# Cost-balanced placement of projection pieces in the attention steps, with the convolution and dt step numbers derived from that placement

A Trainium2 kernel in raw Bass, reviewed for correctness before it was run.

## The reference

~~~python
import jax, jax.numpy as jnp
from jax import lax
import numpy as np
D_MODEL = 1024
BATCH = 1
SEQ = 1024
DEPTH = 1
CHUNK = 64
Q_BLOCK = 128
PLE_DIM = 256
DEEPNORM_ALPHA = (2 * DEPTH) ** 0.25
DEEPNORM_BETA = (8 * DEPTH) ** -0.25
LN_EPS = 1e-5
RMS_EPS = 1e-6
MIX_WIDTH = D_MODEL
HEAD_DIM = 64
POOL_WIDTH = MIX_WIDTH // 4
POOL_GROUPS = 4
POOL_GROUP_DIM = POOL_WIDTH // POOL_GROUPS
POOL_WINDOWS = (2, 4, 8, 16)
SSD_WIDTH = 3 * MIX_WIDTH // 8
SSD_HEADS = SSD_WIDTH // HEAD_DIM
SSD_GROUPS = 2
SSD_STATE = 128
SSD_CONV = 4
SSD_XBC_WIDTH = SSD_WIDTH + 2 * SSD_GROUPS * SSD_STATE
SB_WIDTH = MIX_WIDTH - POOL_WIDTH - SSD_WIDTH
SB_HEADS = SB_WIDTH // HEAD_DIM
COL_POOL = 0
COL_Z = COL_POOL + POOL_WIDTH
COL_XBC = COL_Z + SSD_WIDTH
COL_DT = COL_XBC + SSD_XBC_WIDTH
COL_Q = COL_DT + SSD_HEADS
COL_K = COL_Q + SB_WIDTH
COL_V = COL_K + SB_WIDTH
IN_COLS = COL_V + SB_WIDTH
D_FF = ((8 * D_MODEL // 3 + 255) // 256) * 256
FFN_CONV = 3
kernel_name = 'hybrid_pool_ssd_stickbreak_deepnorm_trunk'
def layer_norm(x, g, b):
    xf = x.astype(jnp.float32)
    mu = jnp.mean(xf, axis=-1, keepdims=True)
    var = jnp.mean(jnp.square(xf - mu), axis=-1, keepdims=True)
    y = (xf - mu) * lax.rsqrt(var + LN_EPS)
    return (y * g + b).astype(x.dtype)
def causal_depthwise_conv(x, w, b):
    k = w.shape[0]
    s_ = x.shape[1]
    xp = jnp.pad(x, ((0, 0), (k - 1, 0), (0, 0)))
    out = b
    for j in range(k):
        out = out + xp[:, j:j + s_] * w[j]
    return out
def multiscale_pool(u, w_pool, scale):
    b_, s_, _ = u.shape
    ug = u.reshape(b_, s_, POOL_GROUPS, POOL_GROUP_DIM).astype(jnp.float32)
    cs = jnp.concatenate([jnp.zeros_like(ug[:, :1]), jnp.cumsum(ug, axis=1)], axis=1)
    t = jnp.arange(s_)[:, None]
    win = jnp.array(POOL_WINDOWS, dtype=jnp.int32)[None, :]
    lo = jnp.maximum(t + 1 - win, 0)
    lower = cs[:, lo, jnp.arange(POOL_GROUPS)[None, :]]
    count = (t + 1 - lo).astype(jnp.float32)
    pooled = (cs[:, 1:] - lower) / count[..., None] - ug
    mixed = jnp.einsum('bsgc,gcd->bsgd', pooled.astype(u.dtype), w_pool)
    return mixed.reshape(b_, s_, POOL_WIDTH) * scale
def ssd_chunked_scan(xs, dt, a, bm, cm):
    b_, s_, h_, p_ = xs.shape
    c_ = s_ // CHUNK
    r_ = h_ // SSD_GROUPS
    xdt = (xs.astype(jnp.float32) * dt[..., None]).reshape(b_, c_, CHUNK, SSD_GROUPS, r_, p_)
    adt = (dt * a).reshape(b_, c_, CHUNK, SSD_GROUPS, r_)
    a_cum = jnp.cumsum(jnp.moveaxis(adt, 2, -1), axis=-1)
    bc = bm.astype(jnp.float32).reshape(b_, c_, CHUNK, SSD_GROUPS, SSD_STATE)
    cc = cm.astype(jnp.float32).reshape(b_, c_, CHUNK, SSD_GROUPS, SSD_STATE)
    causal = jnp.tril(jnp.ones((CHUNK, CHUNK), dtype=bool))
    seg = a_cum[..., :, None] - a_cum[..., None, :]
    decay = jnp.where(causal, jnp.exp(jnp.where(causal, seg, 0.0)), 0.0)
    cb = jnp.einsum('bclgn,bcsgn->bcgls', cc, bc)
    y_diag = jnp.einsum('bcgrls,bcsgrp->bclgrp', cb[:, :, :, None] * decay, xdt)
    decay_to_end = jnp.exp(a_cum[..., -1:] - a_cum)
    states = jnp.einsum('bclgn,bcgrl,bclgrp->bcgrpn', bc, decay_to_end, xdt)
    chunk_decay = jnp.exp(a_cum[..., -1])
    def carry_state(h, inp):
        st, dec = inp
        return h * dec[..., None, None] + st, h
    h0 = jnp.zeros_like(states[:, 0])
    _, h_prev = lax.scan(carry_state, h0, (jnp.moveaxis(states, 1, 0), jnp.moveaxis(chunk_decay, 1, 0)))
    h_prev = jnp.moveaxis(h_prev, 0, 1)
    y_off = jnp.einsum('bclgn,bcgrpn,bcgrl->bclgrp', cc, h_prev, jnp.exp(a_cum))
    return (y_diag + y_off).reshape(b_, s_, h_, p_)
def ssd_mixer(z, xbc, dt_raw, conv_w, conv_b, dt_bias, a_log, d_skip, norm_w):
    b_, s_, _ = xbc.shape
    xbc = jax.nn.silu(causal_depthwise_conv(xbc, conv_w, conv_b))
    xs = xbc[..., :SSD_WIDTH].reshape(b_, s_, SSD_HEADS, HEAD_DIM)
    bm = xbc[..., SSD_WIDTH:SSD_WIDTH + SSD_GROUPS * SSD_STATE].reshape(b_, s_, SSD_GROUPS, SSD_STATE)
    cm = xbc[..., SSD_WIDTH + SSD_GROUPS * SSD_STATE:].reshape(b_, s_, SSD_GROUPS, SSD_STATE)
    dt = jax.nn.softplus((dt_raw + dt_bias).astype(jnp.float32))
    a = -jnp.exp(a_log.astype(jnp.float32))
    y = ssd_chunked_scan(xs, dt, a, bm, cm) + xs.astype(jnp.float32) * d_skip[:, None]
    hg = (y.reshape(b_, s_, SSD_WIDTH) * jax.nn.silu(z.astype(jnp.float32)))
    hg = hg.reshape(b_, s_, SSD_GROUPS, SSD_WIDTH // SSD_GROUPS)
    hg = hg * lax.rsqrt(jnp.mean(jnp.square(hg), axis=-1, keepdims=True) + RMS_EPS)
    return (hg.reshape(b_, s_, SSD_WIDTH) * norm_w).astype(xbc.dtype)
def stick_breaking_attention(q, k, v):
    b_, s_, h_, d_ = q.shape
    scale = d_ ** -0.5
    outs = []
    for start in range(0, s_, Q_BLOCK):
        end = start + Q_BLOCK
        z = jnp.einsum('bqhd,bkhd->bhqk', q[:, start:end], k[:, :end]).astype(jnp.float32) * scale
        t_idx = start + jnp.arange(Q_BLOCK)[:, None]
        s_idx = jnp.arange(end)[None, :]
        strict = s_idx < t_idx
        log_not = jnp.where(strict, jax.nn.log_sigmoid(-z), 0.0)
        tail = lax.cumsum(log_not, axis=3, reverse=True) - log_not
        weights = jnp.where(strict, jnp.exp(jax.nn.log_sigmoid(z) + tail), 0.0)
        outs.append(jnp.einsum('bhqk,bkhd->bqhd', weights.astype(v.dtype), v[:, :end]))
    return jnp.concatenate(outs, axis=1)
def conv_glu_ffn(x, w_up, conv_w, conv_b, w_down):
    up = causal_depthwise_conv(x @ w_up, conv_w, conv_b)
    gate, val = up[..., :D_FF], up[..., D_FF:]
    return (jax.nn.silu(gate) * val) @ w_down
def setup_inputs(seed: int = 0) -> dict:
    key = jax.random.key(seed)
    ks = jax.random.split(key, 26)
    def nrm(k, shape, scale):
        return jax.random.normal(k, shape, jnp.float32) * scale
    dt0 = jnp.exp(jax.random.uniform(ks[6], (DEPTH, SSD_HEADS), jnp.float32, np.log(1e-3), np.log(1e-1)))
    return {
        'x': nrm(ks[0], (BATCH, SEQ, D_MODEL), 1.0),
        'p': nrm(ks[1], (DEPTH, BATCH, SEQ, PLE_DIM), 1.0),
        'w_in': nrm(ks[2], (DEPTH, D_MODEL, IN_COLS), D_MODEL ** -0.5),
        'pool_w': nrm(ks[3], (DEPTH, POOL_GROUPS, POOL_GROUP_DIM, POOL_GROUP_DIM), POOL_GROUP_DIM ** -0.5),
        'pool_scale': 1.0 + nrm(ks[4], (DEPTH, POOL_WIDTH), 0.1),
        'ssd_conv_w': nrm(ks[5], (DEPTH, SSD_CONV, SSD_XBC_WIDTH), SSD_CONV ** -0.5),
        'ssd_conv_b': nrm(ks[7], (DEPTH, SSD_XBC_WIDTH), 0.01),
        'ssd_dt_bias': dt0 + jnp.log(-jnp.expm1(-dt0)),
        'ssd_a_log': jnp.log(jax.random.uniform(ks[8], (DEPTH, SSD_HEADS), jnp.float32, 1.0, 16.0)),
        'ssd_d': 1.0 + nrm(ks[9], (DEPTH, SSD_HEADS), 0.1),
        'ssd_norm_w': 1.0 + nrm(ks[10], (DEPTH, SSD_WIDTH), 0.05),
        'w_out': nrm(ks[11], (DEPTH, MIX_WIDTH, D_MODEL), MIX_WIDTH ** -0.5 * DEEPNORM_BETA),
        'ln1_g': 1.0 + nrm(ks[12], (DEPTH, D_MODEL), 0.05),
        'ln1_b': nrm(ks[13], (DEPTH, D_MODEL), 0.01),
        'ffn_w_up': nrm(ks[14], (DEPTH, D_MODEL, 2 * D_FF), D_MODEL ** -0.5),
        'ffn_conv_w': nrm(ks[15], (DEPTH, FFN_CONV, 2 * D_FF), FFN_CONV ** -0.5),
        'ffn_conv_b': nrm(ks[16], (DEPTH, 2 * D_FF), 0.01),
        'ffn_w_down': nrm(ks[17], (DEPTH, D_FF, D_MODEL), D_FF ** -0.5 * DEEPNORM_BETA),
        'ln2_g': 1.0 + nrm(ks[18], (DEPTH, D_MODEL), 0.05),
        'ln2_b': nrm(ks[19], (DEPTH, D_MODEL), 0.01),
        'ple_w_gate': nrm(ks[20], (DEPTH, D_MODEL, D_MODEL), D_MODEL ** -0.5),
        'ple_w_proj': nrm(ks[21], (DEPTH, PLE_DIM, D_MODEL), PLE_DIM ** -0.5 * DEEPNORM_BETA),
    }
def reference(x, p, w_in, pool_w, pool_scale, ssd_conv_w, ssd_conv_b, ssd_dt_bias, ssd_a_log, ssd_d,
              ssd_norm_w, w_out, ln1_g, ln1_b, ffn_w_up, ffn_conv_w, ffn_conv_b, ffn_w_down, ln2_g, ln2_b,
              ple_w_gate, ple_w_proj):
    b_, s_, _ = x.shape
    for i in range(DEPTH):
        h = x @ w_in[i]
        pool_out = multiscale_pool(h[..., COL_POOL:COL_Z], pool_w[i], pool_scale[i])
        ssd_out = ssd_mixer(h[..., COL_Z:COL_XBC], h[..., COL_XBC:COL_DT], h[..., COL_DT:COL_Q],
                            ssd_conv_w[i], ssd_conv_b[i], ssd_dt_bias[i], ssd_a_log[i], ssd_d[i], ssd_norm_w[i])
        q = h[..., COL_Q:COL_K].reshape(b_, s_, SB_HEADS, HEAD_DIM)
        k = h[..., COL_K:COL_V].reshape(b_, s_, SB_HEADS, HEAD_DIM)
        v = h[..., COL_V:IN_COLS].reshape(b_, s_, SB_HEADS, HEAD_DIM)
        sb_out = stick_breaking_attention(q, k, v).reshape(b_, s_, SB_WIDTH)
        mix = jnp.concatenate([pool_out.astype(x.dtype), ssd_out.astype(x.dtype), sb_out.astype(x.dtype)], axis=-1) @ w_out[i]
        x = layer_norm(DEEPNORM_ALPHA * x + mix, ln1_g[i], ln1_b[i])
        ffn = conv_glu_ffn(x, ffn_w_up[i], ffn_conv_w[i], ffn_conv_b[i], ffn_w_down[i])
        ple = jax.nn.sigmoid(x @ ple_w_gate[i]) * (p[i] @ ple_w_proj[i])
        x = layer_norm(DEEPNORM_ALPHA * x + ffn + ple, ln2_g[i], ln2_b[i])
    return x
_drawn_inputs = setup_inputs
def setup_inputs(seed=0):
    import zlib
    import numpy as np
    out = dict(_drawn_inputs(seed))
    spreads = {}
    factors = {'pool_scale': 2.836,
     'ssd_conv_b': 8.0,
     'ssd_d': 2.94,
     'ssd_norm_w': 3.986,
     'ln1_b': 5.434,
     'ffn_conv_b': 8.0,
     'ln2_b': 5.693}
    for name, (base, spread) in spreads.items():
        noise = np.random.default_rng([zlib.crc32(name.encode()), seed]).standard_normal(out[name].shape)
        drawn = base * np.exp(spread * noise) if base else spread * noise
        out[name] = __import__('jax').numpy.asarray(drawn.astype(out[name].dtype))
    for name, factor in factors.items():
        out[name] = (out[name] * factor).astype(out[name].dtype)
    return out
~~~

## The kernel before

This version passed the check below.

Parts that the change does not touch are left out, as marked.

~~~python
from contextlib import ExitStack
import numpy as np
import concourse.bass as bass
from concourse import mybir
F32 = mybir.dt.float32
F32R = mybir.dt.float32r
I32 = mybir.dt.int32
SIGN = -2 ** 31
ALU = mybir.AluOpType
ACT = mybir.ActivationFunctionType
P = 128
D = 1024
S = 1024
HALF = 512
KT = D // P
MT = S // P
HEAD = 64
POOL_W = 256
SSD_W = 384
SSD_HEADS = 6
STATE = 128
CONV = 4
FF = 2816
FF_TILES = FF // P
PER_CHUNK = 2
CHUNKS = FF_TILES // PER_CHUNK
FF_CONV = 3
PLE_TILES = 2
ALPHA = 2.0 ** 0.25
LN_EPS = 1e-5
RMS_EPS = 1e-6
SCALE = HEAD ** -0.5
PAIRS = 3
BIG = 3.0e38
NEG = -3.0e4
COL_Z = POOL_W
COL_XBC = COL_Z + SSD_W
COL_DT = COL_XBC + SSD_W + 4 * STATE
COL_Q = COL_DT + SSD_HEADS
COL_K = COL_Q + 384
COL_V = COL_K + 384
H_TILES = ["x0", "x1", "x2", "B0", "B1", "C0", "C1", "z0", "z1", "z2", "p0", "p1"]
WINDOWS = [["v1", "q1", "k1", "x0", "x1", "x2"], ["v2", "q2", "k2", "B0", "B1", "C0"],
           ["dt", "C1", "z0", "z1", "z2", "p0", "p1"]]
IN_TILES = ["v0", "q0", "k0"] + [t for w in WINDOWS for t in w]
IN_COLS = {"q": COL_Q, "k": COL_K, "v": COL_V, "x": COL_XBC, "B": COL_XBC + SSD_W,
           "C": COL_XBC + SSD_W + 2 * STATE, "z": COL_Z, "p": 0}
TURNED = ["v0", "v1", "v2", "dt"]
UNITS = [("in", 0), ("in", 1)] + [("x", i) for i in range(KT)] + [("in", i) for i in range(2, len(IN_TILES))]
OUT_ORDER = [5, 6, 7, 0, 1, 3, 2, 4]
UNITS += [("out", i) for i in OUT_ORDER] + [("gate", 0), ("gate", 1)] + [("p", i) for i in range(PLE_TILES)]
UNITS += [("proj", i) for i in range(PLE_TILES)] + [("gate", i) for i in range(2, KT)]
FFN0 = len(UNITS)
UNITS += [("up", i) for i in range(4)]
for _c in range(1, CHUNKS - 1):
    UNITS += [("up", 4 * _c), ("down", 2 * _c - 2), ("down", 2 * _c - 1)] + [("up", 4 * _c + i) for i in (1, 2, 3)]
UNITS += [("up", 4 * (CHUNKS - 1) + i) for i in range(4)] + [("down", i) for i in range(FF_TILES - 4, FF_TILES)]
UNIT = {u: n for n, u in enumerate(UNITS)}
RAWS = 2
RINGS = 3
RING_OF = {}
for _n, _u in enumerate(UNITS):
    if _u[0] in ("in", "gate", "up", "down") and _n < len(UNITS) - 2:
        RING_OF[_n] = len(RING_OF)
FFN_R0 = RING_OF[FFN0]
TABLES = ["ident", "ones", "tri_le", "mask_lt", "cap_lt", "cap_le", "neg_ge", "neg_lt",
          "pool_cnt", "rms_0", "rms_1", "rms_2", "from_first", "from_last"]
STEPS = [(g, qh, kb, hd) for g in range(PAIRS) for qh in range(2)
         for kb in range(4 * qh + 3, -1, -1) for hd in range(2)]
NSTEP = len(STEPS)
PER_PAIR = NSTEP // PAIRS
def first_col(n):
    _, qh, kb, _ = STEPS[n]
    return max(0, P * kb - HALF * qh)
def on_diagonal(n):
    _, qh, kb, _ = STEPS[n]
    return kb >= 4 * qh
def ple_item(kind, j):
    return (2 * j if j > 1 else j) + (0 if kind == "gate" else 1 if j > 1 else 2)
def raw_place(n):
    return n if n < UNIT[("x", 0)] else n - KT
def projection_plan():
    p = 0
    pro = []
    for name in ("v0", "q0", "k0"):
        for h in range(2):
            pro.append(("tile", name, h, p))
            p += 1
    for h in range(2):
        pro.append(("turn", 0, h, p))
        p += 1
    by_step = []
    for g, window in enumerate(WINDOWS):
        pieces = []
        for i, name in enumerate(window):
            for h in range(2):
                it = ("tile", name, h, p)
                p += 1
                pieces += [(it, 0, 2), (it, 1, 2)]
            if name == "z2":
                pieces.append((("sums", "sums", 0, p), 0, 1))
                p += 1
            if (name[0] == "q" and i == 1) or (name == "C1" and g == 2):
                for hh in range(2):
                    pieces.append((("turn", g + 1, hh, p), 0, 1))
                    p += 1
        for s in range(PER_PAIR):
            a, b = s * len(pieces) // PER_PAIR, (s + 1) * len(pieces) // PER_PAIR
            by_step.append(pieces[a:b])
    return pro, by_step
PROLOGUE, BY_STEP = projection_plan()
PLACE = {}
for _it in PROLOGUE + [x[0] for s in BY_STEP for x in s]:
    PLACE[(_it[1], _it[2]) if _it[0] != "turn" else ("turn%d" % _it[1], _it[2])] = _it[3]
DONE_AT = [[it for it, part, parts in s if part == parts - 1] for s in BY_STEP]
STARTS = {}
for _s, _ps in enumerate(BY_STEP):
    for _it, _part, _parts in _ps:
        if _it[0] == "tile" and _it[2] == 0 and _part == 0:
            STARTS[IN_TILES.index(_it[1])] = _s
SPLIT_AT = {}
for _r in range(5, len(IN_TILES)):
    SPLIT_AT.setdefault(STARTS[_r - 2] + 1, []).append(_r)
CONV_AT = [25, 30, 38, 42, 46, 50, 56]
TAPS_AT = [(26, 27, 28), (31, 33, 34), (39, 40, 41), (43, 44, 45), (47, 48, 50), (51, 53, 54), (58, 59, 61)]
DT_AT = 57
SUMS_AT = 2 + next(s for s, d in enumerate(DONE_AT) if any(it[0] == "sums" for it in d))
GAIN_ON_VECTOR = (3, 5, 6, 7)
LAST_UP = 2 * KT + 4 * CHUNKS - 1
BY_RING = {r: n for n, r in RING_OF.items()}
QK_ORDER = [(it[1], it[2]) for it in PROLOGUE + [i for d in DONE_AT for i in d]
            if it[0] == "tile" and it[1][0] in "qk"]
TASKS = ["xt0", "xt1", "bt0", "bt1", "xt2", "xt3", "st0", "st1", "st2", "st3", "cb0", "cb1", "cu0", "cu1",
         "cu2", "cu3", "yy0", "cu4", "cu5", "yy1", "po0", "po1", "yy2", "rm0", "sp0", "sp2"]
TAIL = TASKS.index("rm0")
def task_place(name):
    pairs = [t % 4 if t < TAIL else 2 + (t - TAIL) % 2 for t in range(len(TASKS))]
    t = TASKS.index(name)
    return pairs[t], pairs[:t].count(pairs[t])
DTN = MT * SSD_HEADS
PARAM_SIZES = {"conv_w": 28, "conv_b": 7, "pool_scale": 2, "pool_inv": 2, "ssd_d": 3, "norm_w": 3, "dt_bias": DTN,
               "a_log": DTN, "ln1_g": KT, "ln1_b": KT, "ff_w": 3 * 2 * FF_TILES, "ff_b": 2 * FF_TILES}
PARAMS, N_PARAMS = {}, 0
for _k, _n in PARAM_SIZES.items():
    PARAMS[_k] = N_PARAMS
    N_PARAMS += _n
def build(nc, ctx, a, out):
    kb = 1024
    top = [2 * kb]
    def put(name, shape, dt=F32, at=None):
        size = -(-4 * int(np.prod(shape[1:])) // 32) * 32
        if at is None:
            at = top[0]
            top[0] += size
        assert at + size <= 229368, (name, at, size)
        return nc.alloc_sbuf_tensor_at(name, shape, dt, offset=at)
    def sem(name):
        return ctx.enter_context(nc.semaphore(name))
    raw = put("raw", [P, RAWS, D])
    wh = put("w_hi", [P, RINGS, D], F32R)
    wl = put("w_lo", [P, RINGS, D], F32R)
    tab = put("tables", [P, len(TABLES), P])
    neg_ge = put("neg_ge_r", [P, P], F32R)
    neg_lt = put("neg_lt_r", [P, P], F32R)
    pool_w = put("pool_w", [P, 2, P])
    par = put("params", [P, N_PARAMS])
    sm = put("small", [P, 10, DTN])
    st = put("ln_stats", [P, MT, 16])
    x0 = top[0]
    xh = put("x_hi", [P, KT, S], F32R)
    xl = put("x_lo", [P, KT, S], F32R)
    mh = put("mix_hi", [P, KT, S], F32R, x0)
    ml = put("mix_lo", [P, KT, S], F32R, x0 + 32 * kb)
    xdt = put("x_dt", [P, MT, SSD_W], F32, x0 + 2 * 4 * kb)
    xw = put("x_weighted", [P, MT, SSD_W], F32, x0 + (32 + 2 * 4) * kb)
    pa = put("pool_a", [P, S], F32, x0 + 32 * kb)
    pb = put("pool_b", [P, S], F32, x0 + 36 * kb)
    slot0 = top[0]
    def over(name, shape, first, dt=F32, of=0):
        assert first + (4 * int(np.prod(shape[1:])) + of * kb) / (4 * kb) <= 28, name
        return put(name, shape, dt, slot0 + (4 * first + of) * kb)
    stage = over("x_stage", [P, KT, S], 0)
    ht = over("h_tiles", [P, len(H_TILES), S], 1)
    sets = [13, 7]
    qh = [over("q_hi%d" % i, [P, S], sets[i], F32R) for i in range(2)]
    ql = [over("q_lo%d" % i, [P, S], sets[i] + 1, F32R) for i in range(2)]
    kh = [over("k_hi%d" % i, [P, S], sets[i] + 2, F32R) for i in range(2)]
    kl = [over("k_lo%d" % i, [P, S], sets[i] + 3, F32R) for i in range(2)]
    vn = [over("v_nat%d" % i, [P, MT, P], sets[i] + 4) for i in range(2)]
    vt = over("v_t", [P, S], 12)
    zs = over("z_scaled", [P, 3, HALF], 18)
    sph = over("sp_hi", [P, 3, HALF], 18, F32R, 6)
    spl = over("sp_lo", [P, 3, HALF], 18, F32R, 12)
    na = over("abs_z", [P, 2, HALF], 18, F32, 18)
    u = over("weights", [P, 2, HALF], 18, F32, 22)
    sp = over("softplus", [P, HALF], 18, F32, 26)
    sb = over("sb_out", [P, PAIRS, S], 25)
    cv = over("conv", [P, 7, S], 0)
    bn = over("b_natural", [P, 2, MT, P], 13)
    hs = over("states", [P, MT, SSD_W], 15)
    cb = over("cb", [P, 2, S], 18)
    wt = [over("decayed%d" % i, [P, 2, S], (20, 25)[i]) for i in range(2)]
    ce = [over("c_scaled%d" % i, [P, 2, S], (22, 13)[i]) for i in range(2)]
    tmp = over("tmp", [P, S], 24)
    out_slots = {5: (25, 26), 6: (27, 13), 7: (14, 11), 0: (12, 15), 1: (16, 17), 2: (18, 19), 3: (20, 21),
                 4: (22, 23)}
    oh = [over("wo_hi%d" % k, [P, D], out_slots[k][0], F32R) for k in range(KT)]
    ol = [over("wo_lo%d" % k, [P, D], out_slots[k][1], F32R) for k in range(KT)]
    acc = over("acc", [P, KT, S], 0)
    yn = over("y_nat", [P, 2, D], 8)
    xn = over("x_nat", [P, D], 10)
    ph = over("p_hi", [P, PLE_TILES, S], 11, F32R)
    pl = over("p_lo", [P, PLE_TILES, S], 13, F32R)
    pwh = over("proj_hi", [P, PLE_TILES, D], 15, F32R)
    pwl = over("proj_lo", [P, PLE_TILES, D], 17, F32R)
    sig = over("sigmoid", [P, 2, S], 19)
    hh = over("h_hi", [P, PER_CHUNK, S], 11, F32R)
    hl = over("h_lo", [P, PER_CHUNK, S], 13, F32R)
    cf = over("conv_ff", [P, 2, S], 21)
    hf = over("h_ff", [P, S], 24)
    lng = over("ln2_gain", [P, D], 8)
    lnb = over("ln2_bias", [P, D], 9)
    on = over("o_norm", [P, 4, D], 24)
    h2h = over("last_h_hi", [P, PER_CHUNK, S], 15, F32R)
    h2l = over("last_h_lo", [P, PER_CHUNK, S], 17, F32R)
    last_w = [[over("last_w%d%d" % (i, j), [P, D], s_, F32R) for j, s_ in enumerate(at)]
              for i, at in enumerate(((10, 23), (19, 20)))]
    ps = ctx.enter_context(nc.psum_tensor("ps", [P, 8, HALF], F32))
    def two(i):
        return ps[:, 2 * i:2 * i + 2, :].rearrange("p b n -> p (b n)")
    def table(name):
        return tab[:, TABLES.index(name), :]
    def param(name, i=0, n=1):
        c = PARAMS[name] + i
        return par[:, c:c + n]
    const_in = sem("const_in")
    const_r = sem("const_r")
    x_raw = [sem("x_raw%d" % i) for i in range(KT)]
    raw_in = [sem("raw_in%d" % i) for i in range(RAWS)]
    hi_done = sem("hi_done")
    split_done = sem("split_done")
    barrier = sem("barrier")
    p_full = sem("p_full")
    p_free = [sem("p_free%d" % i) for i in range(2)]
    qk_hi = sem("qk_hi")
    z_full, zs_done = sem("z_full"), sem("zs_done")
    e_done, l_done, lo_done = sem("e_done"), sem("l_done"), sem("lo_done")
    tri_full, u_done, w_done, av_done = sem("tri_full"), sem("u_done"), sem("w_done"), sem("av_done")
    o_out = sem("o_out")
    dve_chain = sem("dve_chain")
    pool_chain = sem("pool_chain")
    dt_v = sem("dt_v")
    dt_a = sem("dt_a")
    tap_done, conv_done, silu_done = sem("tap_done"), sem("conv_done"), sem("silu_done")
    d_full = sem("d_full")
    d_free = [sem("d_free%d" % i) for i in range(4)]
    decay_done = sem("decay_done")
    arg_done, wexp_done, wt_done = sem("arg_done"), sem("wexp_done"), sem("wt_done")
    xdt_done = sem("xdt_done")
    xw_done = sem("xw_done")
    hg_done, sq_done, nrm_done = sem("hg_done"), sem("sq_done"), sem("nrm_done")
    var_done, sqrt_done = sem("var_done"), sem("sqrt_done")
    rms_done = sem("rms_done")
    mixh = sem("mix_hi_done")
    ssd_split = sem("ssd_split")
    sb_split = sem("sb_split")
    pool_sum = sem("pool_sum")
    pool_scaled = sem("pool_scaled")
    pooled = sem("pooled")
    x_in, y_full, y_read, v_eps, v_sqrt = sem("x_in"), sem("y_full"), sem("y_read"), sem("v_eps"), sem("v_sqrt")
    y_norm, t_full, x1_done, x1_split = sem("y_norm"), sem("t_full"), sem("x1_done"), sem("x1_split")
    u_full, u_free, sig_done = sem("u_full"), sem("u_free"), sem("sig_done")
    tap_ff, tap_mid, silu_ff, prod_mid, h_done = (
        sem("tap_ff"), sem("tap_mid"), sem("silu_ff"), sem("prod_mid"), sem("h_done"))
    dn_full, dn_added = sem("dn_full"), sem("dn_added")
    half_full, half_tap, half_mid, half_conv, half_done = (
        sem("half_full"), sem("half_tap"), sem("half_mid"), sem("half_conv"), sem("half_done"))
    ln_in, o_full, o_eps, o_sqrt, o_aff, o_nrm, o_gain, o_bias = (
        sem("ln_in"), sem("o_full"), sem("o_eps"), sem("o_sqrt"), sem("o_aff"), sem("o_nrm"), sem("o_gain"),
        sem("o_bias"))
    o_last = sem("o_last")
    stored = [sem("stored%d" % i) for i in range(4)]
    def meet(eng, k):
        eng.drain().then_inc(barrier, 1)
        eng.wait_ge(barrier, 4 * k)
    def wait_evacuated(eng, p):
        eng.wait_ge(p_free[p % 2], p // 2 + 1)
    def bank_of(p):
        return ps[:, p if p < 4 else p % 2, :]
    def unit_place(n, lo):
        kind, i = UNITS[n]
        if kind == "x":
            return (xl if lo else xh)[:, i, :]
        if kind == "out":
            return (ol if lo else oh)[i][:, :]
        if kind == "p":
            return (pl if lo else ph)[:, i, :]
        if kind == "proj":
            return (pwl if lo else pwh)[:, i, :]
        if n not in RING_OF:
            return last_w[n - (len(UNITS) - 2)][int(lo)][:, :]
        return (wl if lo else wh)[:, RING_OF[n] % RINGS, :]
    def wait_ring_free(eng, n, it=0):
        if n not in RING_OF or RING_OF[n] < RINGS:
            return
        kind, i = UNITS[BY_RING[RING_OF[n] - RINGS]]
        if kind == "in":
            eng.wait_ge(p_full, PLACE[(IN_TILES[i], 1)] + 1)
        elif kind == "gate":
            eng.wait_ge(u_full, ple_item("gate", i) + 1)
        elif kind == "up":
            eng.wait_ge(u_full, 2 * KT + i + 1 + 4 * it)
        else:
            eng.wait_ge(dn_full, 16 * (i // 2 + 1) + 16 * it)
    def unit_raw(n):
        return stage[:, UNITS[n][1], :] if UNITS[n][0] == "x" else raw[:, n % RAWS, :]
    def hi(n, it=0):
        if UNITS[n][0] == "x":
            nc.scalar.wait_ge(x_raw[UNITS[n][1]], 16)
        else:
            nc.scalar.wait_ge(raw_in[n % RAWS], 16 * (raw_place(n) // RAWS + 1) + 16 * 6 // RAWS * it)
# ... lines 322 to 333 left out
    def _(eng):
# ... lines 335 to 367 left out
        with eng.Fori(0, CHUNKS - 2) as it:
            for j in range(6):
# ... lines 370 to 373 left out
                eng.dma_start(raw[:, n % RAWS, :], src).then_inc(raw_in[n % RAWS], 16)
        for n in range(len(UNITS) - 8, len(UNITS)):
            load(n)
        for m in range(MT):
# ... lines 378 to 385 left out
    def _(eng):
        mm = nc.tensor.matmul
        def three(dst, w_hi, w_lo, x_hi, x_lo, first, last):
            mm(dst, w_hi, x_hi, start=first, stop=False)
            mm(dst, w_hi, x_lo, start=False, stop=False)
            return mm(dst, w_lo, x_hi, start=False, stop=last)
        def piece(it, part, parts):
            kind, name, h, p = it
            bank = bank_of(p)
            if part == 0 and p >= 4:
                wait_evacuated(eng, p - 2 if p >= 6 else p - 4)
            if kind == "tile":
                i = IN_TILES.index(name)
                n = UNIT[("in", i)]
                slot = RING_OF[n] % RINGS
                if part == 0 and h == 0:
                    eng.wait_ge(split_done, n + 1)
                for kt in range(part * KT // parts, (part + 1) * KT // parts):
                    c = slice(kt * P, (kt + 1) * P)
                    s_ = slice(h * HALF, (h + 1) * HALF)
                    if name == "dt":
                        mm(bank, wh[:, slot, c], xh[:, kt, s_], start=kt == 0, stop=False)
                        last = mm(bank, wh[:, slot, c], xl[:, kt, s_], start=False, stop=kt == KT - 1)
                    else:
                        last = three(bank, wh[:, slot, c], wl[:, slot, c], xh[:, kt, s_], xl[:, kt, s_],
                                     kt == 0, kt == KT - 1)
            elif kind == "turn":
                for hh_ in range(2):
                    wait_evacuated(eng, PLACE[(TURNED[name], hh_)])
# ... lines 415 to 417 left out
            else:
                eng.wait_ge(dt_v, 2)
                mm(bank[:, 0:DTN], table("tri_le"), sm[:, 5, :], start=True, stop=True)
                last = mm(bank[:, 64:64 + DTN], table("ones"), sm[:, 5, :], start=True, stop=True)
            if part == parts - 1:
                last.then_inc(p_full, 1)
        def z_scores(n):
            g, q_half, key, hd = STEPS[n]
            if n % PER_PAIR == 0:
                for name in ("q%d" % g, "k%d" % g):
                    for h in range(2):
# ... lines 429 to 432 left out
            kc = slice(key * P, (key + 1) * P)
            c0 = first_col(n)
            qc = slice(q_half * HALF + c0, (q_half + 1) * HALF)
            s_ = g % 2
            three(ps[:, 2 + n % 2, c0:], kh[s_][r, kc], kl[s_][r, kc], qh[s_][r, qc], ql[s_][r, qc],
                  True, True).then_inc(z_full, 1)
        def suffix(n):
            hd, c0 = STEPS[n][3], first_col(n)
            first = STEPS[n][2] == 4 * STEPS[n][1] + 3
            eng.wait_ge(lo_done, n + 1)
# ... lines 443 to 446 left out
        def rest_and_values(n):
            g, q_half, key, hd = STEPS[n]
            c0 = first_col(n)
            eng.wait_ge(u_done, n + 1)
            if key:
# ... lines 452 to 455 left out
            o = 2 * g + q_half
            if first and o >= 2:
                eng.wait_ge(o_out, o - 1)
            if first and q_half == 0:
                for h in range(2):
                    wait_evacuated(eng, PLACE[("turn%d" % g, h)])
            eng.wait_ge(w_done, n + 1)
            r = slice(HEAD * hd, HEAD * hd + HEAD)
# ... lines 464 to 475 left out
        for it in PROLOGUE[4:]:
            if it[0] == "turn":
                eng.wait_ge(const_in, 48)
                eng.wait_ge(const_r, 1)
            piece(it, 0, 1)
        for n in range(-2, NSTEP):
            if n >= 0:
                suffix(n)
            if n + 2 < NSTEP:
                z_scores(n + 2)
            for pc in (BY_STEP[0] if n == -1 else BY_STEP[n] if n > 0 else []):
# ... lines 487 to 490 left out
        def bank_pair(name):
            pair, before = task_place(name)
            if before and name[:2] == "sp":
                eng.wait_ge(var_done, 1)
            elif before:
                eng.wait_ge(d_free[pair], before)
            return two(pair)
        def turn(dst, src):
            return nc.tensor.transpose(dst, src, table("ident"))
        def evacuated(name):
            pair, before = task_place(name)
            eng.wait_ge(d_free[pair], before + 1)
        def out_rows(m, kts):
            if kts[0] == OUT_ORDER[0] and m < 2:
                pairs = [task_place(name) for name in TASKS]
                eng.wait_ge(d_free[m], max(b + 1 for q, b in pairs if q == m))
                eng.wait_ge(sb_split, 3)
            t = slice(m * P, (m + 1) * P)
# ... lines 509 to 519 left out
        for name in TASKS:
# ... lines 521 to 551 left out
            elif kind == "bt":
                for c in range(MT):
                    last = turn(dst[:, c * P:(c + 1) * P], cv[:, 3 + i, c * P:(c + 1) * P])
            elif kind == "cb":
                for c in range(MT):
                    t = slice(c * P, (c + 1) * P)
                    last = mm(dst[:, t], cv[:, 3 + i, t], cv[:, 5 + i, t], start=True, stop=True)
            elif kind == "xt":
                for c in range(2):
                    for j in range(3):
                        last = turn(dst[:, c * HALF + j * P:c * HALF + (j + 1) * P],
                                    cv[:, j, (2 * i + c) * P:(2 * i + c + 1) * P])
            elif kind == "st":
# ... lines 565 to 602 left out
        def back(m):
# ... lines 604 to 607 left out
            for kt in range(KT):
                last = turn(dst[:, kt * P:(kt + 1) * P], yn[:, m % 2, kt * P:(kt + 1) * P])
            last.then_inc(t_full, 1)
        for m in range(2, MT):
# ... lines 612 to 615 left out
        def column_tile(item, slot, n, it=0, halves=(0, 1)):
            eng.wait_ge(split_done, n + 1 + 6 * it)
            for h in halves:
                s_ = slice(h * HALF, (h + 1) * HALF)
                for kt in range(KT):
                    c = slice(kt * P, (kt + 1) * P)
                    last = three(two(item % 2)[:, s_], wh[:, slot, c], wl[:, slot, c], mh[:, kt, s_], ml[:, kt, s_],
                                 kt == 0, kt == KT - 1)
                if h == 0 and item == LAST_UP:
                    last.then_inc(half_full, 1)
            if 1 in halves:
# ... lines 627 to 665 left out
        def turn_back(m):
# ... lines 667 to 674 left out
            for kt in range(KT):
                last = turn(two(m % 2)[:, kt * P:(kt + 1) * P], acc[:, kt, m * P:(m + 1) * P])
            last.then_inc(o_full, 1)
        def down(n, d, it=0):
# ... lines 679 to 690 left out
        def last_down(n, d):
            def part(k, i):
                s_, c = slice(k // 8 * HALF, (k // 8 + 1) * HALF), slice(k % 8 * P, (k % 8 + 1) * P)
                h_, l_ = (hh, hl) if i < 2 else (h2h, h2l)
# ... lines 695 to 699 left out
            for k in range(4):
                eng.wait_ge(dn_added, d + k - 3)
                part(k, 0)
                part(k, 1)
            eng.wait_ge(split_done, n + 4)
            eng.wait_ge(half_done, 1)
            for k in range(16):
# ... lines 707 to 710 left out
                if k >= 4:
                    eng.wait_ge(dn_added, d + k - 3)
                    part(k, 0)
                    part(k, 1)
                part(k, 2)
                part(k, 3).then_inc(dn_full, 1)
        for t in range(4):
            up(t, FFN0 + t)
# ... lines 719 to 725 left out
        with eng.Fori(0, CHUNKS - 3) as it:
            chunk(2, n1 + 6, it)
        n = len(UNITS) - 8
        for t in range(4):
            up(4 * (CHUNKS - 1) + t, n + t)
# ... lines 731 to 734 left out
    def _(eng):
        act = nc.scalar.activation
        def evacuate(it):
            kind, name, h, p = it
            if kind == "sums" or (kind == "turn" and name == 3):
                return
            eng.wait_ge(p_full, p + 1)
            bank = bank_of(p)
            s_ = slice(h * HALF, (h + 1) * HALF)
            if kind == "turn":
                act(vn[name % 2][:, 4 * h:4 * h + 4, :].rearrange("p m n -> p (m n)"), bank,
                    ACT.Copy).then_inc(p_free[p % 2], 1)
            elif name in H_TILES:
                if name == "p1":
                    for hh_ in range(2):
                        wait_evacuated(eng, PLACE[("turn3", hh_)])
                act(ht[:, H_TILES.index(name), s_], bank, ACT.Copy).then_inc(p_free[p % 2], 1)
            elif name in TURNED:
                g = TURNED.index(name)
                if g:
                    for hh_ in range(2):
                        wait_evacuated(eng, PLACE[("turn%d" % (g - 1), hh_)])
                act(vt[:, s_], bank, ACT.Copy).then_inc(p_free[p % 2], 1)
            else:
# ... lines 759 to 771 left out
        for it in PROLOGUE[4:]:
            evacuate(it)
        for n in range(-2, NSTEP + 1):
            if 0 <= n + 1 < NSTEP:
                k, c0 = n + 1, first_col(n + 1)
                eng.wait_ge(zs_done, k + 1)
                act(na[:, k % 2, c0:], na[:, k % 2, c0:], ACT.Exp, scale=-1.0).then_inc(e_done, 1)
                eng.wait_ge(e_done, k + 1)
                act(na[:, k % 2, c0:], na[:, k % 2, c0:], ACT.Ln, bias=1.0).then_inc(l_done, 1)
            if 0 <= n < NSTEP:
                c0 = first_col(n)
                eng.wait_ge(u_done, n + 1)
                act(u[:, n % 2, c0:], u[:, n % 2, c0:], ACT.Exp).then_inc(w_done, 1)
            if 0 <= n + 2 < NSTEP:
                k, c0 = n + 2, first_col(n + 2)
                eng.wait_ge(z_full, k + 1)
                if k >= 3:
                    eng.wait_ge(u_done, k - 2)
                act(zs[:, k % 3, c0:], ps[:, 2 + k % 2, c0:], ACT.Copy, scale=SCALE)
                act(na[:, k % 2, c0:], ps[:, 2 + k % 2, c0:], ACT.Abs, scale=SCALE).then_inc(zs_done, 1)
            for it in (DONE_AT[n - 1] if 1 <= n <= NSTEP else []):
                evacuate(it)
            for r in SPLIT_AT.get(n, []):
                hi(UNIT[("in", r)])
            if n in CONV_AT:
                j = CONV_AT.index(n)
                for hh_ in range(2):
                    wait_evacuated(eng, PLACE[(H_TILES[j], hh_)])
                if j:
                    eng.wait_ge(conv_done, j)
                act(cv[:, j, :], ht[:, j, :], ACT.Identity, scale=param("conv_w", 4 * j + 3),
                    bias=param("conv_b", j)).then_inc(tap_done, 1)
            if n == DT_AT + 1:
                eng.wait_ge(dt_v, 1)
                act(sm[:, 2, :], sm[:, 1, :], ACT.Exp).then_inc(dt_a, 1)
# ... lines 807 to 809 left out
            if n == SUMS_AT:
                eng.wait_ge(decay_done, 1)
                act(sm[:, 8, :], sm[:, 8, :], ACT.Exp).then_inc(dt_a, 1)
                act(sm[:, 9, :], sm[:, 7, :], ACT.Exp).then_inc(dt_a, 1)
            if n >= 1 and STEPS[n - 1][2] == 0 and STEPS[n - 1][3] == 1:
                g, q_half = STEPS[n - 1][:2]
                eng.wait_ge(av_done, n)
                act(sb[:, g, q_half * HALF:(q_half + 1) * HALF], ps[:, 6 + q_half, :],
                    ACT.Copy).then_inc(o_out, 1)
            if n == NSTEP - 1:
                eng.wait_ge(conv_done, 7)
                for j in range(3):
# ... lines 822 to 878 left out
        act(tmp[:, :], tmp[:, :], ACT.Sqrt).then_inc(sqrt_done, 1)
        for k, unit in enumerate(OUT_ORDER[5:]):
            hi(UNIT[("out", unit)])
            i = (1, 0, 2)[k]
# ... lines 883 to 912 left out
        def tap(c, t, it=0):
            item = 2 * KT + 4 * c + t
            eng.wait_ge(u_full, item + 1 + 4 * it)
            if c or t >= 2:
                eng.wait_ge(h_done, 2 * c + t // 2 + 2 * it)
            w, b = PARAMS["ff_w"] + 3 * (4 * c + t) + 2, PARAMS["ff_b"] + 4 * c + t
# ... lines 919 to 950 left out
        with eng.Fori(0, CHUNKS - 3) as it:
            chunk(2, n1 + 6, it)
        c, n = CHUNKS - 1, len(UNITS) - 8
        tap(c, 0)
        hi(n + 3)
# ... lines 956 to 978 left out
    def _(eng):
# ... lines 980 to 985 left out
        def evacuate(it):
            kind, name, h, p = it
            if kind == "sums":
                eng.wait_ge(p_full, p + 1)
                v.tensor_copy(sm[:, 6:8, :], ps[:, p % 2, 0:128].rearrange("p (k n) -> p k n", k=2)[:, :, 0:DTN]
                              ).then_inc(p_free[p % 2], 1)
                wait_evacuated(eng, p)
                v.tensor_tensor(sm[:, 8, :], sm[:, 7, :], sm[:, 6, :], ALU.subtract).then_inc(decay_done, 1)
            elif kind == "turn" and name == 3:
                eng.wait_ge(p_full, p + 1)
                f = slice(4 * h * SSD_HEADS, 4 * (h + 1) * SSD_HEADS)
# ... lines 997 to 1000 left out
                v.tensor_tensor(by_tile(sm[:, 0, f]), by_tile(sm[:, 0, f]), src[:, :, HEAD:HEAD + SSD_HEADS],
                                ALU.add).then_inc(p_free[p % 2], 1)
            elif kind == "tile" and name[0] in "qk":
                g, s_ = int(name[1]), slice(h * HALF, (h + 1) * HALF)
                eng.wait_ge(qk_hi, QK_ORDER.index((name, h)) + 1)
# ... lines 1006 to 1021 left out
        for it in PROLOGUE[4:]:
            evacuate(it)
        for n in range(-2, NSTEP + 1):
            if 0 <= n < NSTEP:
                c0, hd = first_col(n), STEPS[n][3]
                eng.wait_ge(tri_full, n + 1)
                if n >= 2:
# ... lines 1029 to 1034 left out
                ins.then_inc(u_done, 1)
            if 0 <= n + 1 < NSTEP:
                k, c0 = n + 1, first_col(n + 1)
                eng.wait_ge(l_done, k + 1)
                if k:
                    eng.wait_ge(lo_done, k)
                link(v.scalar_tensor_tensor(out=sp[:, c0:], in0=zs[:, k % 3, c0:], scalar=0.0,
                                            in1=na[:, k % 2, c0:], op0=ALU.max, op1=ALU.add))
                if on_diagonal(k):
                    d = sp[:, c0:c0 + P]
# ... lines 1045 to 1048 left out
                v.tensor_tensor(spl[:, k % 3, c0:], sp[:, c0:], sph[:, k % 3, c0:].bitcast(F32),
                                ALU.subtract).then_inc(lo_done, 1)
            for it in (DONE_AT[n - 1] if 1 <= n <= NSTEP else []):
                evacuate(it)
            for r in SPLIT_AT.get(n, []):
                if IN_TILES[r] == "dt":
                    split_dt(UNIT[("in", r)])
                else:
                    lo(UNIT[("in", r)])
            for j, at in enumerate(TAPS_AT):
                if n in at:
                    b = at.index(n) + 1
                    if b == 1:
                        eng.wait_ge(tap_done, j + 1)
                    ins = v.scalar_tensor_tensor(out=cv[:, j, b:], in0=ht[:, j, :S - b],
                                                 scalar=param("conv_w", 4 * j + 3 - b), in1=cv[:, j, b:],
                                                 op0=ALU.mult, op1=ALU.add)
                    if b < CONV - 1:
                        link(ins)
                    else:
                        ins.then_inc(conv_done, 1)
            if n == DT_AT:
                wait_evacuated(eng, PLACE[("turn3", 1)])
                v.tensor_scalar(sm[:, 1, :].bitcast(I32), sm[:, 0, :].bitcast(I32), SIGN, None,
                                ALU.bitwise_or).then_inc(dt_v, 1)
            if n == DT_AT + 2:
                eng.wait_ge(dt_a, 2)
                link(v.scalar_tensor_tensor(out=sm[:, 3, :], in0=sm[:, 0, :], scalar=0.0, in1=sm[:, 2, :],
                                            op0=ALU.max, op1=ALU.add))
                v.scalar_tensor_tensor(out=sm[:, 5, :], in0=sm[:, 3, :], scalar=-1.0, in1=sm[:, 4, :],
                                       op0=ALU.mult, op1=ALU.mult).then_inc(dt_v, 1)
# ... lines 1080 to 1121 left out
        for k in range(4):
            src, free = task("st%d" % k)
            for c in range(2 if k < 3 else 1):
# ... lines 1125 to 1128 left out
                ins = v.tensor_tensor(hs[:, ch + 1, :], hs[:, ch + 1, :], src[:, c * HALF:c * HALF + SSD_W], ALU.add)
                if c or k == 3:
                    ins.then_inc(free, 1)
                    evacuated("st%d" % k)
# ... lines 1133 to 1241 left out
        def product(c, i, it=0):
# ... lines 1243 to 1247 left out
            hi_, lo_ = (h2h, h2l) if last else (hh, hl)
            if c and not last:
                eng.wait_ge(dn_full, 16 * c + 16 * it)
            v.tensor_copy(hi_[:, i, :], hf[:, :]).then_inc(prod_mid, 1)
# ... lines 1252 to 1290 left out
        with eng.Fori(0, CHUNKS - 3) as it:
            chunk(2, n1 + 6, it)
        c, n = CHUNKS - 1, len(UNITS) - 8
        conv(c, 0)
        lo(n + 3)
# ... lines 1296 to 1302 left out
        def last_half(h):
# ... lines 1304 to 1306 left out
            for b, done in ((1, half_mid), (2, half_conv)):
                t = slice(max(h * HALF, b), (h + 1) * HALF)
                v.scalar_tensor_tensor(out=cf[:, 1, t], in0=src[:, t.start - b:t.stop - b],
                                       scalar=param("ff_w", w + 2 - b), in1=cf[:, 1, t],
# ... lines 1311 to 1335 left out
        gain(m)
        eng.wait_ge(o_gain, len(GAIN_ON_VECTOR))
        v.tensor_tensor(on[:, m % 4, :], on[:, m % 4, :], lnb[:, :], ALU.add).then_inc(o_last, 1)
    @block.gpsimd
# ... lines 1340 to 1397 left out
def _tables():
    i, j = np.arange(P)[:, None], np.arange(P)[None, :]
    one = lambda c: np.broadcast_to(c, (P, P)).astype(np.float32)
    cnt = np.ones((P, P), np.float32)
    for tile in range(2):
        for half in range(2):
            w = (2, 4, 8, 16)[2 * tile + half]
            cnt[HEAD * half:HEAD * half + HEAD, 16 * tile:16 * tile + 16] = w / np.minimum(np.arange(16) + 1, w)
    t = {"ident": one(i == j), "ones": one(i >= 0), "tri_le": one(i <= j), "mask_lt": one(i < j),
         "cap_lt": np.where(i < j, BIG, NEG), "cap_le": np.where(i <= j, BIG, NEG),
# ... lines 1408 to 1413 left out
def kernel(**inputs):
# ... lines 1415 to 1419 left out
    dt_cols = np.concatenate([dt_half, dt_half], axis=1)
    cols = np.concatenate([dt_cols if t == "dt" else
                           w_in[:, IN_COLS[t[0]] + P * int(t[1]):IN_COLS[t[0]] + P * int(t[1]) + P]
                           for t in IN_TILES], axis=1)
# ... lines 1424 to 1432 left out
    lanes = lambda v, n: np.broadcast_to(np.tile(v, n), (P, n * len(v)))
    cw = g["ssd_conv_w"][0].reshape(CONV, 7, P).transpose(2, 1, 0).reshape(P, 28)
    fw = g["ffn_conv_w"][0].reshape(FF_CONV, 2 * FF_TILES, P).transpose(2, 1, 0)[:, order].reshape(P, -1)
    fb = _columns(g["ffn_conv_b"][0])[:, order]
# ... lines 1437 to 1451 left out
    aps = {k: nc.dram_tensor(k, v.shape, mybir.dt.from_np(v.dtype), kind="ExternalInput").ap()
           for k, v in arrays.items()}
    out = nc.dram_tensor("out", (S, D), F32, kind="ExternalOutput").ap()
# ... lines 1455 to 1459 left out
~~~

## The change

The change spreads the input-projection pieces over the 24 attention steps of each head pair by estimated TensorE work instead of by piece count. Narrow causal steps then take more projection work and full-width steps take less. A piece is held back to the next step when the PSUM bank it needs would be filled in the same step. The step numbers for the SSD convolution, its taps and the dt chain, previously written by hand, are now computed from the resulting plan.

~~~diff
--- before.py
+++ after.py
@@ -103,11 +103,24 @@
             if (name[0] == "q" and i == 1) or (name == "C1" and g == 2):
                 for hh in range(2):
                     pieces.append((("turn", g + 1, hh, p), 0, 1))
                     p += 1
+        cost = [1 if it[0] == "sums" else 2 if it[0] == "turn" else 8 if it[1] == "dt" else 12
+                for it, _, _ in pieces]
+        steps = [11 * (HALF - first_col(g * PER_PAIR + s)) / HALF for s in range(PER_PAIR)]
+        per_step = (sum(cost) + sum(steps)) / PER_PAIR
+        used, i = 0.0, 0
         for s in range(PER_PAIR):
-            a, b = s * len(pieces) // PER_PAIR, (s + 1) * len(pieces) // PER_PAIR
-            by_step.append(pieces[a:b])
+            used += steps[s]
+            now = []
+            while i < len(pieces) and (used + cost[i] / 2 <= (s + 1) * per_step or s == PER_PAIR - 1):
+                if any(part == parts - 1 and it[3] == pieces[i][0][3] - 2 for it, part, parts in now):
+                    break
+                now.append(pieces[i])
+                used += cost[i]
+                i += 1
+            by_step.append(now)
+        assert i == len(pieces)
     return pro, by_step
 PROLOGUE, BY_STEP = projection_plan()
 PLACE = {}
 for _it in PROLOGUE + [x[0] for s in BY_STEP for x in s]:
@@ -120,11 +133,15 @@
             STARTS[IN_TILES.index(_it[1])] = _s
 SPLIT_AT = {}
 for _r in range(5, len(IN_TILES)):
     SPLIT_AT.setdefault(STARTS[_r - 2] + 1, []).append(_r)
-CONV_AT = [25, 30, 38, 42, 46, 50, 56]
-TAPS_AT = [(26, 27, 28), (31, 33, 34), (39, 40, 41), (43, 44, 45), (47, 48, 50), (51, 53, 54), (58, 59, 61)]
-DT_AT = 57
+def evacuated_at(*names):
+    return 1 + max(s for s, d in enumerate(DONE_AT) for it in d if it[:2] in names)
+CONV_AT, TAPS_AT = [], []
+for _name in H_TILES[:7]:
+    CONV_AT.append(max([evacuated_at(("tile", _name)) + 1] + [t[-1] + 1 for t in TAPS_AT[-1:]]))
+    TAPS_AT.append([s for s in range(CONV_AT[-1] + 1, NSTEP) if s not in SPLIT_AT][:CONV - 1])
+DT_AT = evacuated_at(("turn", 3)) + 1
 SUMS_AT = 2 + next(s for s, d in enumerate(DONE_AT) if any(it[0] == "sums" for it in d))
 GAIN_ON_VECTOR = (3, 5, 6, 7)
 LAST_UP = 2 * KT + 4 * CHUNKS - 1
 BY_RING = {r: n for n, r in RING_OF.items()}
~~~

## The check

The check is the build for the chip, then a run in the instruction-level simulator with its race detector on. The run must end, and the outputs must be finite and agree with the reference within bounds. The ways it can end:

A. it passes
B. a data race: two accesses to the same memory (SBUF, PSUM or DRAM) that nothing orders, a PSUM bank conflict among them
C. a semaphore race: a wait that different increments can meet, or an increment or clear that is not ordered with a wait and can change what the wait sees
D. deadlock or hang: instructions wait on each other for ever, whether the build finds the cycle, the simulator stops, or the run times out
E. NaN or inf turns up in an output or on the way
F. wrong values: finite, but they differ from the reference by more than the check allows
G. a read of memory that was never written or still holds another tile's data, or an access out of bounds
H. the build refuses the kernel: no space, an operand or instruction that the hardware rules do not allow, or a check of the builder such as low-precision accumulation
I. the chip stops the program with an error

## The review, before the run

The change moves only step numbers. Piece order, `p` numbering, `PLACE`, banks, ring slots and arithmetic are untouched. The main danger is therefore a deadlock from a step-indexed wait, followed by a slot reused too early.

**Plan, worked out.** Step costs sum to 198 per pair. Piece costs sum to 292, 292 and 325, so `per_step` is 20.42, 20.42 and 21.79.
- Window 0 starts: v1 0, q1 3, k1 7, x0 10, x1 14, x2 19. x0, x1 and x2 finish at 13, 18 and 23.
- Window 1 repeats this 24 steps later. B0, B1 and C0 finish at 37, 42 and 47.
- Window 2 starts: dt 48, C1 49, z0 53, z1 56, z2 59, sums and p0 63, p1 68. p1 ends at 71.
- Step 23 of every window has one piece left, so the `break` cannot leave work behind and `assert i == len(pieces)` holds.
- The closest comparisons, such as 414 against 414.04 and 347 against 347.08, are far from rounding error.

**Bank evacuation.** `piece` waits for `p - 2`. ACT and DVE evacuate `DONE_AT[n - 1]` in iteration n, which needs only `suffix(n)` and `z_scores(n + 2)`. PE issues both before step n's pieces. Only `p - 2` finishing in the same step would hang, and the new `break` excludes that. It fires once, at step 52: C1's second half (p=39) finishes there, so the second turn-3 piece (p=41) moves to 53. Turn-3 also needs the dt halves, which finish at 48 and 49. `p_free` is incremented by ACT and DVE, but in the attention steps p+2 cannot start before p is evacuated, so the increments stay ordered there.

**Weight ring.** `SPLIT_AT` becomes 1, 4, 8, 11, 15, 20, 25, 28, 32, 35, 39, 44, 49, 50, 54, 57, 60 for units 5 to 21. Among the tightest cases:
- z1 splits at 50 and needs dt's slot, whose last matmul is in step 49.
- z0 splits at 49 and starts at 53.
- p0 splits at 57 and needs z0, done at 56.

Every split precedes its first use and follows the step that frees its slot.

**Convolution.** `CONV_AT` is 15, 20, 25, 39, 44, 49, 54. Taps are at 16-18, 21-23, 26/27/29, 40-42, 45-47, 51-53 and 55/56/58. Each list has three entries, so `conv_done` reaches 7 well before ACT waits for it at step 71. ACT at `CONV_AT[j]` needs DVE only up to the previous iteration, and DVE's first tap needs the previous ACT iteration, so there is no cycle.

**Earlier writes to `cv`.** `cv[j]` occupies slot j, which holds `ht[j-1]`. ACT waits `conv_done >= j` first. Slot 0 held only `x_stage`, last read by the splits PE waited for before the projections. The parameters are covered through PE's `const_in` 48 wait before turn0, whose `p_full` ACT waits for.

**Set-1 q/k/v slots.** C1, z and p0 land in slots 7-11. Pair 1's last score read is at PE step 45 and its last value read at 47, both ahead of the C1 and p0 matmuls whose `p_full` ACT awaits. p1 overwrites `vt` only after turn3 is evacuated. q2, k2 and turn2 replace pair 0's set at 29 and later, after its last PE reads at 21 and 23.

**dt chain.** Turn-3's second half is evacuated at 54, so `DT_AT` is 55. ACT runs at 56 and `dt_v` reaches 2 at DVE iteration 57. PE's `eng.wait_ge(dt_v, 2)` for sums is at step 63, so there are six steps of slack. DVE evacuates sums at 64 and ACT uses `decay_done` at `SUMS_AT` = 65, inside the loop.

**Pair deadlines.** k1 is done at 9, and `z_scores(24)` is issued at 22. Window 1 has the same margin.

**Numerics.** Accumulation order within each tile and tap order are the same, so results should match the passing version.

The place that deserves the least trust is the hold-back rule. It checks only `p - 2`, while turn and sums carry further waits that are safe through spacing, not through a check. The numbers above show that spacing holds. A smaller doubt is step-dependent code in the omitted DVE and GpSimd lines.

Chances: A 91%, B 2%, C 1%, D 4%, E 0.3%, F 0.7%, G 0.5%, H 0.4%, I 0.1%.

Forecast: A

## The result

The version passed the check.

## An earlier try

An earlier version of this change deadlocked:

~~~text
DeadlockException: Deadlock detected!
simulate(): machine quiescent with 9 timeline(s) still parked — deadlock:
  core 0 I-188: parked on SemWait { wait: SyncWait { sync_type: semaphore, id: 113, ant_name: Some("split_done"), wait_mode: sem_ge_imm, wait_value: Some(28), wait_reg: None }, receive_overhead_ns: 0 }
  core 0 I-1924: parked on SemWait { wait: SyncWait { sync_type: semaphore, id: 117, ant_name: Some("p_free1"), wait_mode: sem_ge_imm, wait_value: Some(20), wait_reg: None }, receive_overhead_ns: 12 }
  core 0 I-5896: parked on SemWait { wait: SyncWait { sync_type: semaphore, id: 125, ant_name: Some("u_done"), wait_mode: sem_ge_imm, wait_value: Some(54), wait_reg: None }, receive_overhead_ns: 8 }
  core 0 I-5898: parked on DeviceAcquire { device: Engine { engine: Activation, component: WAIT_STAGE }, role: OTHER, parts: DeviceParts { mask: 65535, mode: 0 } }
  core 0 I-7467: parked on SemWait { wait: SyncWait { sync_type: semaphore, id: 124, ant_name: Some("tri_full"), wait_mode: sem_ge_imm, wait_value: Some(54), wait_reg: None }, receive_overhead_ns: 11 }
[cut]
~~~

From that version to this one:

~~~diff
--- before.py
+++ after.py
@@ -107,22 +107,25 @@
         cost = [1 if it[0] == "sums" else 2 if it[0] == "turn" else 8 if it[1] == "dt" else 12
                 for it, _, _ in pieces]
         steps = [11 * (HALF - first_col(g * PER_PAIR + s)) / HALF for s in range(PER_PAIR)]
         per_step = (sum(cost) + sum(steps)) / PER_PAIR
         used, i = 0.0, 0
         for s in range(PER_PAIR):
             used += steps[s]
             now = []
             while i < len(pieces) and (used + cost[i] / 2 <= (s + 1) * per_step or s == PER_PAIR - 1):
+                if any(part == parts - 1 and it[3] == pieces[i][0][3] - 2 for it, part, parts in now):
+                    break
                 now.append(pieces[i])
                 used += cost[i]
                 i += 1
             by_step.append(now)
+        assert i == len(pieces)
     return pro, by_step
 PROLOGUE, BY_STEP = projection_plan()
 PLACE = {}
 for _it in PROLOGUE + [x[0] for s in BY_STEP for x in s]:
     PLACE[(_it[1], _it[2]) if _it[0] != "turn" else ("turn%d" % _it[1], _it[2])] = _it[3]
 DONE_AT = [[it for it, part, parts in s if part == parts - 1] for s in BY_STEP]
 STARTS = {}
 for _s, _ps in enumerate(BY_STEP):
     for _it, _part, _parts in _ps:
~~~

## Which parts matter

Each of these was run through the same check:

- the change without its part at lines 107 to 109 (from `for s in range(PER_PAIR):`) of the kernel before: passed the check
- the change without its part at lines 124 to 126 (from `CONV_AT = [25, 30, 38, 42, 46, 50, 56]`) of the kernel before: passed the check

## Why

**The hold-back is what the evidence decides.** The earlier try lacked the lines `if any(part == parts - 1 and it[3] == pieces[i][0][3] - 2 for it, part, parts in now):` and `break`, and it deadlocked. The final `assert` was also absent, but it moves no piece.

The place can be counted out. In the last window the cost budget is (325 + 198) / 24 = 21.79 per step. At step 52 the running cost starts at 92.75 against a limit of 108.96.
- C1's last piece (p=39) brings it to 104.75.
- The first turn-3 piece (p=40) brings it to 106.75.
- The second (p=41) tests 107.75 and fits the budget, so the earlier try placed it in step 52 too.

**The cycle, in code order.** PE issues `suffix(52)`, then `z_scores(54)`, then the pieces of step 52. Piece p=41 calls `wait_evacuated(eng, p - 2 ...)`, which waits for `p_free1` to reach 39 // 2 + 1 = 20.

ACT evacuates p=39 in its iteration 53, through `DONE_AT[n - 1]`. Before that, the same iteration waits for `u_done` 54. DVE raises that in its iteration 53, after `eng.wait_ge(tri_full, n + 1)`, also 54. That increment belongs to PE's `suffix(53)`, although the line that raises it is left out. PE issues `suffix(53)` only after step 52's pieces.

The log shows waits for exactly `p_free1` 20, `u_done` 54 and `tri_full` 54. It also shows `split_done` 28. Unit 27 is z2, whose split falls in iteration 54, so it fits as a bystander.

**Why it ends now.** The break moves p=41 to step 53. PE has issued `suffix(53)` and `z_scores(55)` by then, so ACT's iteration 53 can evacuate p=39 first.

**How thin the margin was elsewhere.** In windows 0 and 1 the same turn piece tests 143 against 142.92 at the seventh step, so the budget alone keeps it out. The old count-based plan put p=39 in step 54 and p=41 in step 55. That was also spacing without a check. Other pairs are apart already: p=47 finishes in step 62, and p=49, which needs it evacuated, starts in step 63.

**Derived step numbers.** `CONV_AT` becomes 15, 20, 25, 39, 44, 49, 54 and `DT_AT` becomes 55. Each is later than the evacuation it needs, because `evacuated_at` adds 1 to the finishing step and the callers add 1 more. The chain `+ [t[-1] + 1 for t in TAPS_AT[-1:]]` keeps each convolution after the taps of the one before. ACT also waits for `conv_done` j and DVE for `tap_done`, so order does not rest on the numbers alone.

**The sums piece.** PE waits for `dt_v` 2 before it, at step 63. DVE reaches the second increment in iteration `DT_AT + 2` = 57. Had the dt chain ended after iteration 63, PE would hold up the very steps DVE needs. That slip was not run.

**Runs with a part left out.** The new placement with the old hand-written numbers passed. Those numbers (25 to 56, and 57) are all at or after the derived ones, so they stayed late enough, and the dt chain still ends in iteration 59, before the sums piece at step 63. The old placement with derived numbers also passed. On that plan turn 3 ends in step 55, and the formula gives 57, the old `DT_AT`. So neither half needs the other in order to pass.

**Not settled.** No run shows that the new placement is faster. Step-dependent code in the left-out lines is covered only by the pass itself. The lines that raise `tri_full` are not printed, although the logged values fit.

## On a chip

The pass does not say whether the cost weights (12, 8, 2 and 1 per piece, 11 per full-width step) match TensorE time on the chip; nothing shown measures them. The cycle of the earlier try is made of semaphore waits and program order in the code, so avoiding it does not rest on timing.

## The review in hindsight

The forecast was right. The deciding step was the bank paragraph: "Only `p - 2` finishing in the same step would hang, and the new `break` excludes that. It fires once, at step 52". The earlier try confirms it to the number, parked on `p_free1` 20, which is p=39, with ACT and DVE in iteration 53.

Naming the hold-back rule as the place to look hardest was also sound, since the earlier try, which lacked it, deadlocked. The doubt the review gave, the further waits of turn and sums, did no harm in the runs.

The review gave the near ties 414 against 414.04 and 347 against 347.08 as rounding questions only. It did not mention that at 143 against 142.92 the budget alone keeps the same turn piece out of the same step in windows 0 and 1. That comparison shows how little separated those windows from the hang in the earlier try, which had no hold-back.

The review checked the derived convolution and dt numbers thoroughly. The runs show that the old hand-written numbers would also have passed under the new plan.

## What to carry to other kernels

When work is moved between the steps of a software pipeline, list for each item what it waits for and in which step the other engine releases it. If that release comes after a wait on the issuing engine's next step, the two items must not share a step. Put that rule in the planner as a check, because spacing that holds by budget or count can vanish when one window has more work. Step numbers that follow from a plan are safer derived from it, though hand-written ones can pass too. For either kind, check that each number is late enough for what it reads and early enough for what waits on it: a dt chain ending after iteration 63 here would have blocked the sums piece.
